# A change to a kernel

A Trainium2 kernel in Tile. Each change is traced through the code before it is run; then its result is given, and at the end why.

## The inputs

From the reference program:

~~~python
D_MODEL = 1024
BATCH = 1
SEQ = 256
DEPTH = 2
GRID_W = 64
CTX_LEN = 256
N_MIXERS = 2
N_POOL_GROUPS = 4
POOL_WINDOWS = (2, 4, 8, 16)
POOL_GROUP_DIM = D_MODEL // N_POOL_GROUPS
HEAD_DIM = 128
N_Q_HEADS = D_MODEL // HEAD_DIM
N_KV_HEADS = 2
Q_PER_KV = N_Q_HEADS // N_KV_HEADS
QKV_DIM = (N_Q_HEADS + 2 * N_KV_HEADS) * HEAD_DIM
ROPE_THETA = 10000.0
Q_BLOCK = 128
D_FF = 4 * D_MODEL
N_MOD = 6
EPS = 1e-6
N_POOL_LAYERS = (DEPTH + 1) // 2
N_ATTN_LAYERS = DEPTH // 2
DEPTH_2 = 4
N_MIXERS_2 = 3
HEAD_DIM_2 = 64
PLE_DIM = 256
D_FF_2 = 4 * D_MODEL
NORM_EPS = 1e-6
NEG_INF = -1e30
REL_BUCKETS = 32
REL_MAX_DIST = 128
REL_HEADS = D_MODEL // HEAD_DIM_2
DA_HEADS = D_MODEL // (2 * HEAD_DIM_2)
DA_IN = 3 * D_MODEL
NSA_HEADS = D_MODEL // HEAD_DIM_2
NSA_KV_GROUPS = 4
NSA_GROUP_SIZE = NSA_HEADS // NSA_KV_GROUPS
NSA_CMP_LEN = 32
NSA_CMP_STRIDE = 16
NSA_CMP_HIDDEN = 256
NSA_SEL_LEN = 64
NSA_TOP_N = 16
NSA_WINDOW = 512
NSA_Q_CHUNK = 64
NSA_FORCE_SCORE = 1e4
def setup_inputs(seed=0):
    out = dict(first_inputs(seed))
    for name, value in second_inputs(seed + 1).items():
        if name != "x":
            out[name + "_2"] = value
    return out
def setup_inputs(seed=0):
    import zlib
    import numpy as np
    out = dict(_drawn_inputs(seed))
    spreads = {}
    factors = {'g_q': 8.0, 'g_k': 8.0, 'da_subln_2': 3.255}
    for name, (base, spread) in spreads.items():
        noise = np.random.default_rng([zlib.crc32(name.encode()), seed]).standard_normal(out[name].shape)
        drawn = base * np.exp(spread * noise) if base else spread * noise
        out[name] = __import__('jax').numpy.asarray(drawn.astype(out[name].dtype))
    for name, factor in factors.items():
        out[name] = (out[name] * factor).astype(out[name].dtype)
    return out
~~~

## The kernel

This version passes the check below. Parts that the changes do not touch are left out, as marked.

~~~python
import math
from contextlib import ExitStack
import numpy as np
import concourse.bass as bass
import concourse.tile as tile
from concourse import mybir
from concourse._compat import with_exitstack
F32 = mybir.dt.float32
F32R = mybir.dt.float32r
BF16 = mybir.dt.bfloat16
AF = mybir.ActivationFunctionType
OP = mybir.AluOpType
AX = mybir.AxisListType
PSUM = bass.MemoryType.PSUM
P = 128
D = 1024
# ... lines 17 to 24 stand in the diff
        self.hi, self.lo, self.stream, self.index = hi, lo, stream, index
    def done(self):
        self.stream.done_units.add(self.index)
class Stream:
    def __init__(self, k):
        self.k, self.nc = k, k.nc
# ... lines 31 to 37 stand in the diff
    def add(self, src, units, split=True):
        b = len(self.blocks)
        self.blocks.append((src, split))
        self.open_units[b] = len(units)
# ... lines 42 to 66 stand in the diff
            if b >= RAW_BUFS and self.open_units[b - RAW_BUFS] > 0:
# ... lines 68 to 74 stand in the diff
            self.loaded += 1
    def split_one(self):
        i = self.split
        if i >= len(self.units):
# ... lines 79 to 87 stand in the diff
            return False
        v = self.raw[b]
        if split:
            v = v[:, u[0], u[1]]
            _, a, c = v.shape
            hi = self.k.base.tile([P, 1024], F32R, tag="wh", bufs=W_BUFS, name=f"wh{i}")
            lo = self.k.base.tile([P, 1024], F32R, tag="wl", bufs=W_BUFS, name=f"wl{i}")
            h3 = hi[:, :a * c].rearrange("p (a c) -> p a c", c=c)
            l3 = lo[:, :a * c].rearrange("p (a c) -> p a c", c=c)
# ... lines 97 to 102 stand in the diff
            self.ready[i] = v
        self.split += 1
        return True
    def get(self):
        i = self.cur
        while self.split <= i:
            assert self.split_one(), (i, self.split, self.done_front)
        self.cur += 1
        return self.ready.pop(i)
    def close_whole(self):
        i = self.cur - 1
        self.open_units[self.units[i][0]] -= 1
        self.done_units.add(i)
        self.pump_loads()
# ... lines 117 to 121 left out
def tile_net(ctx: ExitStack, tc: tile.TileContext, A, out, last="all"):
# ... lines 123 to 125 left out
    vec, act, pool_e, pe, sp = nc.vector, nc.scalar, nc.gpsimd, nc.tensor, nc.sync
    ctx.enter_context(tc.manual_schedule())
    base = k.base = ctx.enter_context(tc.tile_pool(name="base", bufs=1))
    psum = ctx.enter_context(tc.tile_pool(name="psum", bufs=1, space=PSUM))
    ws = Stream(k)
    uid = [0]
    def nm(s):
# ... lines 133 to 138 stand in the diff
        def step(self):
            if self.wait > 0:
                self.wait -= 1
                return
            try:
# ... lines 144 to 147 left out
    def start(gen):
        t = Task(gen)
        t.step()
        if t.live:
            bg.append(t)
        return t
    def finish(*tasks):
        for t in tasks:
            while t.live:
                t.wait = 0
                t.step()
            if t in bg:
                bg.remove(t)
    def tick():
        for t in list(bg):
# ... lines 163 to 169 stand in the diff
    def small(pool, cols, tag, bufs):
        return pool.tile([P, cols], F32, tag=tag, bufs=bufs, name=nm(tag))
    def mm3(ps, lh, ll, rh, rl, st, sp_):
        pe.matmul(ps, lh, rh, start=st, stop=False)
        pe.matmul(ps, lh, rl, start=False, stop=False)
        pe.matmul(ps, ll, rh, start=False, stop=sp_)
    cst = base.tile([P, A["consts"].shape[1]], F32, name="cst")
    sp.dma_start(cst, A["consts"])
    ident, tri, selx, selc = (cst[:, i * P:(i + 1) * P] for i in range(4))
# ... lines 179 to 182 left out
    ones = base.tile([P, P], F32, name="ones")
    vec.memset(ones, 1.0)
    mhalf = base.tile([P, 64], F32, name="mhalf")
    pool_e.memset(mhalf, -0.5)
    junk = base.tile([P, 1024], BF16, name="junk")
    def sumsq(dst, src):
        n = src.shape[-1]
        act.activation(junk[:, :n], src, AF.Square, scale=1.0 / 32, accum_out=dst)
    def rpow(dst, src):
        pool_e.tensor_tensor(out=dst, in0=src, in1=mhalf[:, :src.shape[-1]], op=OP.pow)
    X = [base.tile([P, D], F32, name=f"x{t}") for t in range(2)]
# ... lines 194 to 203 stand in the diff
    def plan_sq(w):
        ws.add_rows(w, 0, 4)
        ws.add_rows(w, 512, 4)
    plan_ada(0, range(12))
    plan_mlp(A["w_mlp_in"][0], A["w_mlp_out"][0], after=lambda fb: plan_ada(1, [fb - 1]) if 1 <= fb <= 4 else None)
    ws.add_pairs(wqkv, 1024, 1536, 2)
# ... lines 210 to 213 left out
    for i in range(4):
        if i % 3 == 0:
            w_in, w_out = A["da_w_in_2"][i // 3], A["da_w_out_2"][i // 3]
        elif i == 1:
# ... lines 218 to 220 left out
        if i == 1:
            for c0 in (1536, 1024, 2048):
                ws.add_cols(w_in, c0, c0 + 512, P)
            for j in range(2):
                ws.add_pairs(A["nsa_cmp_w1_2"][0, j], 0, 256, 4)
            ws.add_cols(w_in, 2560, 2608, 48)
            for c0 in (0, 512):
                ws.add_cols(w_in, c0, c0 + 512, P)
        else:
            if i == 2:
                ws.add_cols(w_in, 3072, 3088, 16)
            for r0 in (0, 512):
                ws.add_rows(w_in, r0, 4, 2048, 3072)
# ... lines 234 to 236 left out
        ws.add_rows(A["ple_w_2"][i], 0, 2)
        plan_mlp(A["mlp_w1_2"][i], A["mlp_w2_2"][i])
        plan_sq(A["ple_gate_w_2"][i])
    adas = ExitStack()
    adap = adas.enter_context(tc.tile_pool(name="adap", bufs=1, side="right"))
    blk1 = ExitStack()
    gt2pool = blk1.enter_context(tc.tile_pool(name="gt2pool", bufs=1, side="right"))
# ... lines 244 to 246 left out
    sil = adap.tile([P, 8, 32], F32, name="sil")
# ... lines 248 to 250 left out
    gT2 = base.tile([P, 4, 4, 8], F32, name="gT2")
    epsc = base.tile([P, 1], F32, name="epsc")
    vec.memset(epsc, EPS)
# ... lines 254 to 256 left out
    for t in range(2):
        sp.dma_start(X[t], A["x"][0, t * P:(t + 1) * P, :])
    for t in range(2):
        sp.dma_start(C[t], A["ctx"][0, t * P:(t + 1) * P, :])
    sp.dma_start(bts[0], A["b_ada"][0].rearrange("(b f) -> b f", f=512))
    sp.dma_start(emat, A["emat"])
    XC = X + C
    act.activation(cc[:, 1], cc[:, 0], AF.Tanh, scale=0.5)
    vec.scalar_tensor_tensor(cc[:, 2], cc[:, 1], 1.0, cc[:, 0], op0=OP.add, op1=OP.mult)
# ... lines 266 to 277 stand in the diff
        act.activation(m4, ps, AF.Copy)
        return m4
    def ada_rows(m4, sel):
        ps = bank("acc")
        pe.matmul(ps, sel, m4, start=True, stop=True)
# ... lines 283 to 287 left out
    def gain_row(pool, key, ap1d, tag="gain", bufs=2):
        t = pool.tile([P, D], F32, tag=tag, bufs=bufs, name=nm("gain"))
        sp.dma_start(t, bcast_row(ap1d, D))
        return t
    pre = ExitStack()
    prp = pre.enter_context(tc.tile_pool(name="pre", bufs=1))
# ... lines 294 to 297 left out
    pe.transpose(psg[:, :32], g32, ident[:32, :32])
# ... lines 299 to 302 left out
    pe.transpose(psg[:, :P], g128, ident)
    vec.tensor_copy(gT2.rearrange("p l j c -> p (l j c)"), psg[:, :P])
    ohr = prp.tile([32, 384], F32, name="ohr")
    sp.dma_start(ohr, A["ohr"])
    rel = base.tile([32, 16], F32, name="rel")
# ... lines 308 to 361 left out
    def stats(xt, pool, n=1):
# ... lines 363 to 366 left out
        vec.tensor_scalar(v, m, EPS, None, op0=OP.add)
# ... lines 368 to 376 left out
    for b in range(2):
        m4 = ada(0, 2 + b, ap)
        for s in range(2):
            sl = slice(b * 512, (b + 1) * 512)
# ... lines 381 to 392 left out
    for b in range(2):
        m4 = ada(0, 4 + b, ap)
        for s in range(2):
            sl = slice(b * 512, (b + 1) * 512)
# ... lines 397 to 427 left out
        vec.scalar_tensor_tensor(dst, ps, 1.0, g8.unsqueeze(2).to_broadcast([P, 8, 2]), op0=OP.add, op1=OP.mult)
    scale_col(cols[:, 1], ps_sc, gT1[:, 16:24])
    for b in range(2):
        m4 = ada(0, 10 + b, ap)
        for s in range(2):
            sl = slice(b * 512, (b + 1) * 512)
            vec.tensor_mul(GT2[s][:, sl], ada_rows(m4, (selx, selc)[s]), gpost2[:, sl])
    l0a.close()
    bts.append(adap.tile([12, 512], F32, tag="bt", bufs=1, name="bt1"))
    sp.dma_start(bts[1], A["b_ada"][1].rearrange("(b f) -> b f", f=512))
    def norm_T(xt, mk, hi, lo, tok, sc_col, sh_col, wait=0):
        r = stats(xt, base)
        xn = []
        for hf in range(2):
# ... lines 442 to 444 left out
        if wait:
            yield wait
        for hf in range(2):
# ... lines 448 to 454 left out
            sl = slice(hf * 4, hf * 4 + 4)
# ... lines 456 to 462 left out
    tp_ = tmp.enter_context(tc.tile_pool(name="l0n", bufs=1))
    for t in range(4):
        finish(start(norm_T(XC[t], lambda: tp_.tile([P, 512], F32, tag="n", bufs=6, name=nm("n")), hTh, hTl,
# ... lines 466 to 470 left out
    def act_split(ps, pool, n):
        r = pool.tile([P, 512], F32, tag="relu", bufs=1, name=nm("relu"))
        q = pool.tile([P, 512], F32, tag="sq", bufs=1, name=nm("sq"))
        hi = pool.tile([P, 512], F32R, tag="uh", bufs=n, name=nm("uh"))
        lo = pool.tile([P, 512], F32R, tag="ul", bufs=n, name=nm("ul"))
        act.activation(r, ps, AF.Relu)
        vec.scalar_tensor_tensor(q, ps, 0.0, r, op0=OP.max, op1=OP.mult)
# ... lines 478 to 481 left out
    for fb in range(8):
        U = []
# ... lines 484 to 493 left out
        for t in range(4):
            for hf in range(2):
                ps = bank("acc")
                sl = slice(hf * 512, (hf + 1) * 512)
# ... lines 498 to 522 left out
    l0m.close()
    if last == "l0":
        for t in range(2):
            sp.dma_start(out[0, t * P:(t + 1) * P, :], X[t])
            sp.dma_start(out[0, 256 + t * P:256 + (t + 1) * P, :], C[t])
        blk1.close()
        adas.close()
        return
    main = ctx.enter_context(tc.tile_pool(name="main", bufs=1))
    def w2():
        return main.tile([P, 512], F32, tag="w2", bufs=6, name=nm("w2"))
    def u2(dt=F32):
        return main.tile([P, 512], dt, tag="u", bufs=6, name=nm("u"))
    def xT():
        t = main.tile([P, 2, 8, T], F32R, tag="xT", bufs=2, name=nm("xT"))
        return t[:, 0], t[:, 1]
    TOK = [slice(t * P, (t + 1) * P) for t in range(2)]
    HF = [slice(h * 512, (h + 1) * 512) for h in range(2)]
    def rows_phase(n, lhs, on_tile, lead=LEAD, before=None):
        hi, lo = lhs
        acc, us = {}, []
        def do(t, i):
            if i == 0:
                acc[t] = [bank("acc"), bank("acc")]
            if before:
                before(t, i)
            u = us[i]
            for hf in range(2):
                mm3(acc[t][hf], hi[:, i, TOK[t]], lo[:, i, TOK[t]], u.hi[:, 0, HF[hf]], u.lo[:, 0, HF[hf]], i == 0, i == n - 1)
        tasks = [None, None]
# ... lines 553 to 561 stand in the diff
                tick()
# ... lines 563 to 599 stand in the diff
        for fb in range(8):
# ... lines 601 to 619 stand in the diff
                    if f % 2 == 0:
                        bk = bank("up")
                    for c in range(8):
                        mm3(bk[:, (f % 2) * T:(f % 2 + 1) * T], u.hi[:, c, :], u.lo[:, c, :], hi[:, c, :], lo[:, c, :], c == 0, c == 7)
                        if c == 3:
                            tick()
                    u.done()
                    if f % 2:
                        U.append(usplit(bk))
                    tick()
            def down(t, f, u):
                uh, ul = U[f // 2]
                o = (f % 2) * T + t * P
                if t not in acc:
                    acc[t] = [bank("acc"), bank("acc")]
# ... lines 635 to 641 stand in the diff
                    tick()
                    down(1, f, u)
                    u.done()
                    tick()
            else:
                us = [ws.get() for _ in range(4)]
                for t in range(2):
                    for f in range(4):
# ... lines 650 to 659 stand in the diff
        h, l = u2(F32R), u2(F32R)
        act.activation(r, ps, AF.Relu)
        vec.scalar_tensor_tensor(q, ps, 0.0, r, op0=OP.max, op1=OP.mult)
        act.activation(h, q, AF.Copy)
        vec.tensor_sub(l, q, h.bitcast(F32))
        return h, l
    hx, hc = xT(), xT()
    for t in range(4):
        dst, s = (hx, hc)[t // 2], t // 2
        finish(start(norm_T(XC[t], w2, dst[0], dst[1], TOK[t % 2],
                            lambda c: cols[:, 3, c, s:s + 1], lambda c: cols[:, 2, c, s:s + 1])))
    blk1.close()
    l1 = ExitStack()
    lp = l1.enter_context(tc.tile_pool(name="l1", bufs=1))
# ... lines 674 to 712 left out
    us = [ws.get() for _ in range(4)]
# ... lines 714 to 716 left out
        ps = acc[t]
# ... lines 718 to 730 left out
        tp = bank("tp", (P, 2, P))
# ... lines 732 to 735 left out
        (hi, lo), tt = src4[t]
# ... lines 737 to 749 left out
        for hf in range(2):
# ... lines 751 to 756 left out
        for hf in range(2):
# ... lines 758 to 775 left out
        tp = bank("tp", (P, 4, P))
# ... lines 777 to 787 left out
    def ada1(b):
        m4 = ada(1, b, main_m4)
        sl = HF[b % 2]
# ... lines 791 to 800 left out
        else:
            vec.tensor_mul(GT2l[:, sl], ada_rows(m4, selx), gpost2[:, sl])
    class M4:
        def tile(self, shape, dt, tag, bufs, name):
            return u2()
# ... lines 806 to 809 left out
    at = []
    ab = 4
    for t in range(2):
        finish(qtasks[t])
        for h in range(8):
            at.append(start(attn_task(h, t)))
            tick()
            if h % 2:
                ada1(ab)
                ab += 1
                tick()
    finish(*at)
    xt = xT()
    def chain1(t, ys):
        post(t, ys, GTr, epsc)
        yield 1
# ... lines 826 to 846 stand in the diff
            return
            yield
    ready = mlp(xt, ready, chain2)
    if last == "l1":
        finish(*ready)
        l1.close()
        adas.close()
# ... lines 854 to 860 stand in the diff
    def gain_of(i, j):
        g = b2.tile([P, D], F32, tag="gain", bufs=1, name=nm("gain"))
        sp.dma_start(g, bcast_row(A["norm_g_2"][i, j], D))
        return g
    def bias_pair(p):
        b = b2.tile([P, 2, T], F32, tag="bias", bufs=3, name=nm("bias"))
# ... lines 867 to 881 stand in the diff
        ps = bank(tag, (P, T))
        for c in range(8):
            mm3(ps, u.hi[:, c, :], u.lo[:, c, :], hi[:, c, :], lo[:, c, :], c == 0, c == 7)
            if c == 3:
                tick()
        u.done()
        return ps
    def softmax(s, bias, w, nm4, z4, j):
        for sl, bl, o in ((slice(0, 256), bias[:, 0:256], 1), (slice(256, 384), bias[:, 128:256], 0)) if bias.shape[-1] == T \
                else ((slice(0, 256), bias[:, 0:256], 1), (slice(256, 384), bias[:, 256:384], 0)):
            vec.tensor_tensor_reduce(out=w[:, sl], in0=s[:, sl], in1=bl, scale=-1.0, scalar=3e38, op0=OP.add, op1=OP.min,
                                     accum_out=nm4[:, j + o:j + o + 1])
            act.activation(w[:, sl], w[:, sl], AF.Exp, bias=nm4[:, j + o:j + o + 1], scale=-1.0,
                           accum_out=z4[:, j + o:j + o + 1])
    def scores(qT, kT, rows):
        s = bank("acc", (P, 384))
        pe.matmul(s[:, 0:256], qT[rows, 128:256], kT[rows, 0:256], start=True, stop=True)
        pe.matmul(s[:, 256:384], qT[rows, 0:128], kT[rows, 0:128], start=True, stop=True)
        return s
    def transposed(w, mk):
        tp = bank("tp", (P, 384))
        pe.transpose(tp[:, 0:128], w[:, 256:384], ident)
        pe.transpose(tp[:, 128:256], w[:, 0:128], ident)
        pe.transpose(tp[:, 256:384], w[:, 128:256], ident)
        pt = mk()
        act.activation(pt[:, :384], tp, AF.Copy)
        return pt
# ... lines 909 to 917 stand in the diff
            yield
# ... lines 919 to 932 stand in the diff
        def head(h, qT, kT):
            if h + 2 < 8:
                biases[h + 2] = bias_pair(h + 2)
# ... lines 936 to 954 stand in the diff
            pe.matmul(o[:, 1, :], pt[:, 128:256], v[0], start=True, stop=False)
            pe.matmul(o[:, 1, :], pt[:, 256:384], v[1], start=False, stop=True)
            m = small(pool, 4, "da_m", 4)
            on = w2()
            for t in range(2):
# ... lines 960 to 968 stand in the diff
            g = sg[:, 1, ia:ia + 1]
            act.activation(oT[0][:, h, :], tp, AF.Copy, scale=g)
            vec.scalar_tensor_tensor(oT[1][:, h, :], tp, g, oT[0][:, h, :].bitcast(F32), op0=OP.mult, op1=OP.subtract)
        for h in range(8):
            qk = []
            for R in (Rq, Rb):
                ps = cols_unit(xin[i])
                t_ = pool.tile([P, T], F32, tag="qk", bufs=6, name=nm("qk"))
                vec.tensor_mul(t_, ps, R)
                qk.append(t_)
                tick()
            heads.append(start(head(h, *qk)))
        return oT, heads
    def fox_attn(i, ready, pool):
        bf = pool.tile([P, 16], F32, tag="bf", bufs=1, name="bf")
        sp.dma_start(bf, bcast_row(A["fox_b_f_2"][0], 16))
        fu = ws.get()
        fg = bank("up", (P, 2, 16))
        z = small(pool, 32, "fz", 4).rearrange("p (t h) -> p t h", t=2)
        hi, lo = xin[i]
        def forget(t, j):
            if j:
# ... lines 991 to 1001 stand in the diff
        act.activation(e, e, AF.Exp, scale=-1.0)
        act.activation(e, e, AF.Ln, bias=1.0)
        vec.scalar_tensor_tensor(lf, z, 0.0, e, op0=OP.min, op1=OP.subtract)
        c_ps = bank("tp", (P, 2, 16))
        pe.matmul(c_ps[:, 0, :], tri, lf[:, 0, :], start=True, stop=True)
        pe.matmul(c_ps[:, 1, :], ones, lf[:, 0, :], start=True, stop=False)
        pe.matmul(c_ps[:, 1, :], tri, lf[:, 1, :], start=False, stop=True)
        cq = small(pool, 32, "fcq", 1).rearrange("p (t h) -> p t h", t=2)
# ... lines 1010 to 1012 left out
        pe.matmul(ct[:16, 128:256], lf[:, 0, :], ones, start=True, stop=False)
        pe.matmul(ct[:16, 128:256], lf[:, 1, :], tri, start=False, stop=True)
        nct = pool.tile([16, T], F32, tag="nct", bufs=1, name="nct")
        vec.tensor_scalar(nct, ct[:16, :], -1.0, None, op0=OP.mult)
        cd = dram.tile([16, T], F32, name="cd")
        act.dma_start(cd, nct)
        def decay_pair(p):
            b = b2.tile([P, 2, T], F32, tag="bias", bufs=3, name=nm("ck"))
# ... lines 1021 to 1025 left out
        def pair(f, qT, kT):
# ... lines 1027 to 1030 left out
            st = small(pool, 16, "fx_st", 4)
# ... lines 1032 to 1068 left out
    def nsa_attn(i, ready, pool, asc):
        hi, lo = xin[i]
# ... lines 1071 to 1076 left out
        Vs = [u2() for _ in range(2)]
        def put_keys(j, c, ps, Rb):
            for hf in range(2):
                vec.tensor_mul(KD[j][HALF[hf], 2 * c + hf, :], ps[HALF[hf], :], Rb[HALF[hf], :])
                act.dma_start(KD[j][HALF[1 - hf], 2 * c + hf, :], KD[j][HALF[hf], 2 * c + hf, :])
        def put_vals(j, c, ps):
            for t in range(2):
                act.activation(Vs[j][:, t * T + c * P:t * T + (c + 1) * P], ps[:, TOK[t]], AF.Copy, scale=rr[i][t])
        def keys_vals(j, lead):
            us = [ws.get() for _ in range(4)]
            bk = [bank("acc", (P, T)) for _ in range(4)]
            for t in range(2):
                if lead:
                    finish(ready[t])
                for f in range(4):
                    for c in range(8):
                        w, x = (us[f].hi[:, c, :], us[f].lo[:, c, :]), (hi[:, c, TOK[t]], lo[:, c, TOK[t]])
                        a, b = (w, x) if f < 2 else (x, w)
                        mm3(bk[f][:, TOK[t]], *a, *b, c == 0, c == 7)
                    if t:
                        us[f].done()
# ... lines 1098 to 1104 stand in the diff
        Ds = []
        dsc = ExitStack()
        dpool = dsc.enter_context(tc.tile_pool(name="nsad", bufs=1))
        for j in range(2):
            Dt = dpool.tile([P, 4, 18, 16], F32, tag="D", bufs=2, name=nm("D"))
            D3 = Dt.rearrange("p g a b -> p g (a b)")
            pool_e.memset(D3[:, :, 255:288], 0.0)
            for c in range(2):
                ps = cols_unit(xin[i])
                w = w2()[:, :T]
                vec.tensor_mul(w, ps, Rb)
# ... lines 1116 to 1119 left out
                tick()
            Ds.append(Dt)
        bk = keys_vals(1, False)
        for c in range(2):
            put_keys(1, c, bk[c], Rb)
            put_vals(1, c, bk[2 + c])
        gel = []
        for j in range(2):
            xh, xl = [], []
            for a in range(2):
                w = w2()
                vec.tensor_tensor(out=w.rearrange("p (j g n) -> p j g n", j=8, g=4),
                                  in0=Ds[j][:, :, a:a + 16, 0:16:2].rearrange("p g n j -> p j g n"),
                                  in1=peT[:, j, 8 * a:8 * a + 8].unsqueeze(2).unsqueeze(3).to_broadcast([P, 8, 4, 16]), op=OP.add)
                h, l = u2(F32R), u2(F32R)
# ... lines 1135 to 1165 left out
        ps = bank("tp", (P, 64))
        for m in range(2):
            pe.matmul(ps, kd[:, m].rearrange("p u d -> p (u d)"), gel[0][:, m, :], start=m == 0, stop=m == 1)
        kc = pool.tile([P, 64], F32, tag="kc", bufs=1, name="kc")
# ... lines 1170 to 1178 left out
        ps = bank("tp", (P, 4, 64))
# ... lines 1180 to 1185 left out
        ps = bank("up", (P, 2, 48))
# ... lines 1187 to 1191 left out
        act.activation(gts, gts, AF.Tanh, scale=0.5)
        vec.tensor_scalar(gts, gts, 1.0, 0.5, op0=OP.add, op1=OP.mult)
# ... lines 1194 to 1227 left out
        def pair(f, qT):
# ... lines 1229 to 1233 left out
            for c in range(2):
# ... lines 1235 to 1246 left out
                for j in range(2):
                    for sl, o in ((slice(0, 256), 1), (slice(256, 384), 0)):
                        vec.tensor_scalar(W[j][:, sl], W[j][:, sl], st[:, 8 + 2 * j + o:9 + 2 * j + o], None, op0=OP.mult)
                yield 2
                pts.append([transposed(w, u2) for w in W])
                yield 1
            finish(ctask[g])
            o = bank("up", (P, T))
            for c in range(2):
                h4 = (2 * f + c) % 4
                gs = slice(g * 64, (g + 1) * 64)
# ... lines 1258 to 1265 left out
        for f in range(8):
            ps = cols_unit(xin[i])
            t_ = late.tile([P, T], F32, tag="qk", bufs=4, name=nm("qk"))
            vec.tensor_mul(t_, ps, Rq)
            qs.append(t_)
            tick()
            if f % 2:
                ctask[f // 2] = start(compressed(f // 2, qs[f - 1:f + 1]))
                for e in (f - 1, f):
                    if tasks:
                        finish(tasks[-1])
                    tasks.append(start(pair(e, qs[e])))
                    if e < f or f == 7:
# ... lines 1279 to 1288 stand in the diff
            oT, tasks = nsa_attn(i, ready, pool, asc)
        else:
            oT, tasks = fox_attn(i, ready, pool)
        ecol = [small(base, 2, "ecol", 4) for _ in range(2)]
        box = {}
        def chain_mix(t, ys):
# ... lines 1295 to 1328 stand in the diff
            for hf in range(2):
# ... lines 1330 to 1336 stand in the diff
                tick()
        g3 = gain_of(i, 3)
        xr = {}
        def chain_mlp(t, ys):
# ... lines 1341 to 1349 stand in the diff
                w = w2()
                act.activation(w, ys[hf], AF.Tanh, scale=0.5)
                vec.scalar_tensor_tensor(w, w, 1.0, pp[t][:, HF[hf]], op0=OP.add, op1=OP.mult)
                vec.tensor_add(X[t][:, HF[hf]], X[t][:, HF[hf]], w)
# ... lines 1354 to 1369 stand in the diff
        if ready is None:
            return
def _bucket(d):
    n = np.maximum(d, 0)
    nf = np.maximum(n, 1).astype(np.float32)
    large = 16 + (np.log(nf / np.float32(16)) / np.float32(math.log(8)) * np.float32(16)).astype(np.int32)
    return np.where(n < 16, n, np.minimum(large, 31))
def _consts():
# ... lines 1378 to 1394 left out
    ident = np.eye(P, dtype=np.float32)
    tri = np.triu(np.ones((P, P), np.float32))
# ... lines 1397 to 1416 left out
    for g, w in enumerate((2, 4, 8, 16)):
        for i in range(T):
            lo, hi = max(i - w // 2, 0), min(i + w - w // 2, T)
# ... lines 1420 to 1429 left out
    arrays, A = {}, {}
# ... lines 1431 to 1433 left out
        A[name] = nc.dram_tensor(f"in_{name}_dram", a.shape, mybir.dt.from_np(a.dtype), kind="ExternalInput").ap()
    (shape, dtype), = outs
# ... lines 1436 to 1446 left out
~~~

## The check

Each version is built for the chip and then run in the instruction-level simulator with its race detector on. The run must end, and the outputs must be finite and agree with the reference within bounds. A version can fail by a data race, a semaphore race, a deadlock, NaN or inf, wrong values, a read of memory that it has not written, or a refusal by the build. The simulator fills memory that was never written with NaN and refuses most reads of bytes that still belong to an earlier tile. Tile gives a tile its slot at its first write; tiles of one tag take their slots in the order in which the code first writes them, while other ready work may be reordered; a deadlock over slots is found when the kernel is built.

## Change 1, to the kernel above

~~~diff
--- before.py
+++ after.py
@@ -17,8 +17,8 @@
 T = 256
 EPS = 1e-6
 NEG = -1e30
-RAW_BUFS = 3
-W_BUFS = 6
+RAW_BUFS = 4
+W_BUFS = 8
 LEAD = 4
 class Unit:
     def __init__(self, hi, lo, stream, index):
@@ -31,7 +31,8 @@
         self.blocks, self.units = [], []
         self.loaded = self.split = self.cur = 0
         self.done_units = set()
-        self.done_front = 0
+        self.done_front = self.nsplit = 0
+        self.split_ids = []
         self.raw = {}
         self.ready = {}
         self.open_units = {}
@@ -42,25 +43,34 @@
         for u in units:
             self.units.append((b, u, split))
     def add_rows(self, w, r0, n, c0=0, c1=D):
-        src = w[r0:r0 + n * P, c0:c1].rearrange("(k p) f -> p k f", p=P)
-        self.add(src, [(slice(j, j + 1), slice(0, c1 - c0)) for j in range(n)])
+        for r in range(0, n, 2):
+            m = min(2, n - r)
+            src = w[r0 + r * P:r0 + (r + m) * P, c0:c1].rearrange("(k p) f -> p k f", p=P)
+            self.add(src, [(slice(j, j + 1), slice(0, c1 - c0)) for j in range(m)])
     def add_cols(self, w, c0, c1, step):
-        src = w[:, c0:c1].rearrange("(k p) f -> p k f", p=P)
-        n = src.shape[1]
-        self.add(src, [(slice(0, n), slice(f, min(f + step, c1 - c0))) for f in range(0, c1 - c0, step)])
+        for b0 in range(c0, c1, 2 * step):
+            b1 = min(b0 + 2 * step, c1)
+            src = w[:, b0:b1].rearrange("(k p) f -> p k f", p=P)
+            n = src.shape[1]
+            self.add(src, [(slice(0, n), slice(f, min(f + step, b1 - b0))) for f in range(0, b1 - b0, step)])
     def add_cols_inter(self, w, starts, n):
-        at = len(self.units)
-        for c0 in starts:
-            self.add_cols(w, c0, c0 + n, P)
-        m = n // P
-        got = self.units[at:]
-        self.units[at:] = [got[b * m + f] for f in range(m) for b in range(len(starts))]
+        for b0 in range(0, n, 2 * P):
+            at = len(self.units)
+            for c0 in starts:
+                self.add_cols(w, c0 + b0, c0 + b0 + 2 * P, P)
+            got = self.units[at:]
+            self.units[at:] = [got[b * 2 + f] for f in range(2) for b in range(len(starts))]
     def add_pairs(self, w, c0, c1, kstep):
-        src = w[:, c0:c1].rearrange("(k p) f -> p k f", p=P)
-        n = src.shape[1]
-        self.add(src, [(slice(j, j + kstep), slice(0, c1 - c0)) for j in range(0, n, kstep)])
+        n = w.shape[0] // P
+        for k0 in range(0, n, 2 * kstep):
+            src = w[k0 * P:(k0 + 2 * kstep) * P, c0:c1].rearrange("(k p) f -> p k f", p=P)
+            self.add(src, [(slice(j, j + kstep), slice(0, c1 - c0)) for j in (0, kstep)])
     def add_whole(self, src):
         self.add(src, [None], split=False)
+    def ndone(self):
+        while self.done_front < len(self.split_ids) and self.split_ids[self.done_front] in self.done_units:
+            self.done_front += 1
+        return self.done_front
     def pump_loads(self):
         while self.loaded < len(self.blocks):
             b = self.loaded
@@ -68,7 +78,7 @@
                 return
             src, _ = self.blocks[b]
             _, a, c = src.shape
-            t = self.k.base.tile([P, 4096], F32, tag="raw", bufs=RAW_BUFS, name=f"raw{b}")
+            t = self.k.base.tile([P, 2048], F32, tag="raw", bufs=RAW_BUFS, name=f"raw{b}")
             v = t[:, :a * c].rearrange("p (a c) -> p a c", c=c)
             self.nc.sync.dma_start(v, src)
             self.raw[b] = v
@@ -79,9 +89,7 @@
             return False
         b, u, split = self.units[i]
         if split:
-            while self.done_front in self.done_units:
-                self.done_front += 1
-            if i - self.done_front >= W_BUFS:
+            if self.nsplit - self.ndone() >= W_BUFS:
                 return False
         self.pump_loads()
         if b not in self.raw:
@@ -97,6 +105,8 @@
             self.nc.scalar.activation(h3, v, AF.Copy)
             self.nc.vector.tensor_sub(l3, v, h3.bitcast(F32))
             self.ready[i] = Unit(h3, l3, self, i)
+            self.nsplit += 1
+            self.split_ids.append(i)
             self.open_units[b] -= 1
             self.pump_loads()
         else:
@@ -133,6 +143,7 @@
         uid[0] += 1
         return f"{s}_{uid[0]}"
     bg = []
+    hold = [0]
     class Task:
         def __init__(self, gen):
             self.gen, self.wait, self.live = gen, 0, True
@@ -163,7 +174,10 @@
             t.step()
             if not t.live:
                 bg.remove(t)
-        ws.split_one()
+        if hold[0]:
+            hold[0] -= 1
+        else:
+            ws.split_one()
     def bank(tag, shape=(P, 512)):
         bufs = {"acc": 4, "up": 2, "tp": 2}[tag]
         return psum.tile(list(shape), F32, tag=tag, bufs=bufs, name=nm(tag))
@@ -194,10 +208,14 @@
     wqkv, wo = A["w_qkv"][0], A["w_o"][0]
     def plan_ada(i, blocks):
         for b in blocks:
-            ws.add_whole(A["w_ada"][i][:, b * 512:(b + 1) * 512].rearrange("(k p) f -> p k f", p=P))
+            for r in range(2):
+                ws.add_whole(A["w_ada"][i][r * 512:(r + 1) * 512, b * 512:(b + 1) * 512].rearrange("(k p) f -> p k f", p=P))
     def plan_mlp(w1, w2, after=None):
         for fb in range(8):
-            ws.add_cols(w1, fb * 512, fb * 512 + 512, P)
+            if fb or after:
+                ws.add_cols(w1, fb * 512, fb * 512 + 512, P)
+            else:
+                ws.add_pairs(w1, 0, 512, 2)
             ws.add_rows(w2, fb * 512, 4)
             if after:
                 after(fb)
@@ -266,12 +284,13 @@
     vec.memset(sil, 0.0)
     vec.tensor_scalar(sil[:, :, 0:2], cc[:, 2], 0.5, None, op0=OP.mult)
     def ada(i, b, pool):
-        raw = ws.get()
         ps = bank("acc")
         for r in range(2):
+            raw = ws.get()
             for j in range(4):
-                kc = r * 4 + j
-                pe.matmul(ps[32 * j:32 * j + 32, :], sil[:, kc, :], raw[:, kc, :], start=r == 0, stop=r == 1 and j > 0)
+                pe.matmul(ps[32 * j:32 * j + 32, :], sil[:, r * 4 + j, :], raw[:, j, :], start=r == 0, stop=r == 1 and j > 0)
+            if r == 0:
+                ws.close_whole()
         pe.matmul(ps[0:32, :], emat[:, b, :], bts[i], start=False, stop=True)
         ws.close_whole()
         m4 = pool.tile([P, 512], F32, tag="m4", bufs=1, name=nm("m4"))
@@ -553,9 +572,9 @@
         for i in range(n):
             us.append(ws.get())
             do(0, i)
+            tick()
             if i == n - 1:
                 tasks[0] = start(on_tile(0, acc[0]))
-            tick()
             if i >= lead:
                 do(1, i - lead)
                 us[i - lead].done()
@@ -563,37 +582,42 @@
         for i in range(max(n - lead, 0), n):
             do(1, i)
             us[i].done()
-            if i < n - 1:
-                tick()
+            tick()
         tasks[1] = start(on_tile(1, acc[1]))
-        tick()
         return tasks
     def post(t, ys, gain, eps_ap):
         m = small(base, 2, "po_m", 4)
         v = small(base, 1, "po_v", 4)
         r = small(base, 1, "po_r", 4)
+        w = [w2(), w2()]
         for hf in range(2):
             sumsq(m[:, hf:hf + 1], ys[hf])
+            vec.tensor_mul(w[hf], ys[hf], gain[:, HF[hf]])
         vec.scalar_tensor_tensor(v, m[:, 0:1], m[:, 1:2], eps_ap, op0=OP.add, op1=OP.add)
         rpow(r, v)
         for hf in range(2):
-            w = w2()
-            vec.scalar_tensor_tensor(w, ys[hf], r, gain[:, HF[hf]], op0=OP.mult, op1=OP.mult)
-            vec.tensor_add(X[t][:, HF[hf]], X[t][:, HF[hf]], w)
+            vec.scalar_tensor_tensor(X[t][:, HF[hf]], w[hf], r, X[t][:, HF[hf]], op0=OP.mult, op1=OP.add)
     def to_T(t, dst, g8):
         hi, lo = dst
         for hf in range(2):
             ps = bank("tp", (P, 4, P))
             for j in range(4):
                 pe.transpose(ps[:, j, :], X[t][:, (hf * 4 + j) * P:(hf * 4 + j + 1) * P], ident)
-            sl = slice(hf * 4, hf * 4 + 4)
+            hold[0] += 1
             if g8 is None:
-                m = ps
+                sl = slice(hf * 4, hf * 4 + 4)
+                act.activation(hi[:, sl, TOK[t]], ps, AF.Copy)
+                vec.tensor_sub(lo[:, sl, TOK[t]], ps, hi[:, sl, TOK[t]].bitcast(F32))
             else:
-                m = w2().rearrange("p (j t) -> p j t", j=4)
-                vec.tensor_mul(m, ps, g8[:, sl].unsqueeze(2).to_broadcast([P, 4, P]))
-            act.activation(hi[:, sl, TOK[t]], m, AF.Copy)
-            vec.tensor_sub(lo[:, sl, TOK[t]], m, hi[:, sl, TOK[t]].bitcast(F32))
+                for j in range(4):
+                    c = hf * 4 + j
+                    act.activation(hi[:, c, TOK[t]], ps[:, j, :], AF.Copy, scale=g8[:, c:c + 1])
+                for j in range(4):
+                    c = hf * 4 + j
+                    vec.scalar_tensor_tensor(lo[:, c, TOK[t]], ps[:, j, :], g8[:, c:c + 1], hi[:, c, TOK[t]].bitcast(F32),
+                                             op0=OP.mult, op1=OP.subtract)
+            if hf == 0:
+                yield 1
     def mlp(xt, ready, on_tile):
         hi, lo = xt
         acc, tasks = {}, [None, None]
@@ -601,19 +625,33 @@
             U = []
             if fb == 0:
                 us = [ws.get() for _ in range(4)]
-                bk = [bank("up"), bank("up")]
+                U = [(u2(F32R), u2(F32R)) for _ in range(2)]
+                sqs = []
+                def sq_T(t):
+                    tp = bank("tp", (P, 4, P))
+                    for f in range(4):
+                        pe.transpose(tp[:, f, :], sqs[t][:, f * P:(f + 1) * P], ident)
+                    for p2 in range(2):
+                        src = tp[:, 2 * p2:2 * p2 + 2, :]
+                        h, l = (x.rearrange("p (f t) -> p f t", f=2)[:, :, TOK[t]] for x in U[p2])
+                        act.activation(h, src, AF.Copy)
+                        vec.tensor_sub(l, src, h.bitcast(F32))
                 for t in range(2):
                     finish(ready[t])
-                    for f in range(4):
-                        o = (f % 2) * T + t * P
-                        for c in range(8):
-                            mm3(bk[f // 2][:, o:o + P], us[f].hi[:, c, :], us[f].lo[:, c, :], hi[:, c, TOK[t]], lo[:, c, TOK[t]],
-                                c == 0, c == 7)
+                    ps = bank("up")
+                    for n in range(4):
+                        for j in range(2):
+                            c = 2 * n + j
+                            mm3(ps, hi[:, c, TOK[t]], lo[:, c, TOK[t]], us[n].hi[:, j, :], us[n].lo[:, j, :], c == 0, c == 7)
                         if t:
-                            us[f].done()
-                            if f % 2:
-                                U.append(usplit(bk[f // 2]))
+                            us[n].done()
+                        if t and n == 1:
+                            sq_T(0)
                         tick()
+                    r, q = w2(), w2()
+                    act.activation(r, ps, AF.Relu)
+                    vec.scalar_tensor_tensor(q, ps, 0.0, r, op0=OP.max, op1=OP.mult)
+                    sqs.append(q)
             else:
                 for f in range(4):
                     u = ws.get()
@@ -635,7 +673,17 @@
                 for hf in range(2):
                     mm3(acc[t][hf], uh[:, o:o + P], ul[:, o:o + P], u.hi[:, 0, HF[hf]], u.lo[:, 0, HF[hf]],
                         fb == 0 and f == 0, fb == 7 and f == 3)
-            if fb < 7:
+            if fb == 0:
+                us = [ws.get() for _ in range(4)]
+                for t in range(2):
+                    if t:
+                        sq_T(1)
+                    for f in range(4):
+                        down(t, f, us[f])
+                        if t:
+                            us[f].done()
+                        tick()
+            elif fb < 7:
                 for f in range(4):
                     u = ws.get()
                     down(0, f, u)
@@ -650,10 +698,8 @@
                         down(t, f, us[f])
                         if t:
                             us[f].done()
-                        if f < 3:
-                            tick()
+                        tick()
                     tasks[t] = start(on_tile(t, acc[t]))
-                    tick()
         return tasks
     def usplit(ps):
         r, q = w2(), w2()
@@ -826,21 +872,24 @@
         yield from norm_T(X[t], w2, xt[0], xt[1], TOK[t], lambda c: cols[:, 1, c, 0:1], lambda c: cols[:, 0, c, 0:1], wait=3)
     ready = rows_phase(8, oT, chain1)
     rr = [[None, None] for _ in range(4)]
+    rtask = {}
     xin = {}
     def mixer_in(i, t):
         if t == 0:
             xin[i] = xT()
-        to_T(t, xin[i], gT2[:, i, 0])
-        m = small(base, 1, "mi_m", 4)
-        r = small(base, 2, "mi_r", 4)
-        sumsq(m, X[t])
-        vec.tensor_scalar(m, m, EPS, None, op0=OP.add)
-        rpow(r[:, 0:1], m)
-        rr[i][t] = r[:, 0:1]
+        yield from to_T(t, xin[i], gT2[:, i, 0])
+        def rstd():
+            yield 3
+            m = small(base, 1, "mi_m", 4)
+            sumsq(m, X[t])
+            vec.tensor_scalar(m, m, EPS, None, op0=OP.add)
+            rpow(rr[i][t], m)
+        rr[i][t] = small(base, 2, "mi_r", 4)[:, 0:1]
+        rtask[i, t] = start(rstd())
     def chain2(t, ys):
         post(t, ys, GT2l, epsc)
-        yield 3
-        mixer_in(0, t)
+        yield 2
+        yield from mixer_in(0, t)
     if last == "l1":
         def chain2(t, ys):
             post(t, ys, GT2l, epsc)
@@ -854,7 +903,6 @@
         for t in range(2):
             sp.dma_start(out[0, t * P:(t + 1) * P, :], X[t])
         return
-    finish(*ready)
     l1.close()
     adas.close()
     b2 = ctx.enter_context(tc.tile_pool(name="b2", bufs=1))
@@ -867,15 +915,19 @@
         act.dma_start(b, biasd[2 * p:2 * p + 2].rearrange("h p j -> p h j"))
         return b
     def rstd_rows(i, pool):
-        ps = bank("tp", (P, T))
-        for t in range(2):
+        Rb = pool.tile([P, 2, T], F32, tag="Rb", bufs=1, name=nm("Rb"))
+        def task():
+            yield 4
+            finish(rtask[i, 0], rtask[i, 1])
             d = w2()
-            vec.tensor_scalar(d[:, :P], ident, rr[i][t], None, op0=OP.mult)
-            pe.matmul(ps[:, TOK[t]], ones, d[:, :P], start=True, stop=True)
-        Rb = pool.tile([P, 2, T], F32, tag="Rb", bufs=1, name=nm("Rb"))
-        act.activation(Rb[:, 0, :], ps, AF.Copy)
-        act.activation(Rb[:, 1, :], ps, AF.Copy, scale=0.125)
-        return Rb[:, 0, :], Rb[:, 1, :]
+            for t in range(2):
+                vec.tensor_scalar(d[:, TOK[t]], ident, rr[i][t], None, op0=OP.mult)
+            yield 1
+            ps = bank("tp", (P, T))
+            pe.matmul(ps, ones, d[:, :T], start=True, stop=True)
+            act.activation(Rb[:, 0, :], ps, AF.Copy)
+            act.activation(Rb[:, 1, :], ps, AF.Copy, scale=0.125)
+        return Rb[:, 0, :], Rb[:, 1, :], task
     def cols_unit(xt, tag="up"):
         hi, lo = xt
         u = ws.get()
@@ -909,9 +961,10 @@
     def put_oT(oT, f, ps):
         act.activation(oT[0][:, f, :], ps, AF.Copy)
         vec.tensor_sub(oT[1][:, f, :], ps, oT[0][:, f, :].bitcast(F32))
-    def v_phase(i, ready, before=None):
+    def v_phase(i, ready, rows, before=None):
         Vt = [[u2(), u2()] for _ in range(2)]
         def on_tile(t, acc):
+            finish(rtask[i, t])
             for hf in range(2):
                 act.activation(Vt[t][hf], acc[hf], AF.Copy, scale=rr[i][t])
             return
@@ -919,14 +972,18 @@
         def bef(t, j):
             if j == 0:
                 finish(ready[t])
+            if t and not j:
+                rows_task.append(start(rows()))
             if before:
                 before(t, j)
+        rows_task = []
         rows_phase(8, xin[i], on_tile, before=bef)
+        finish(*rows_task)
         return Vt
     HALF = [slice(0, 64), slice(64, 128)]
     def diff_attn(i, ia, ready, pool):
-        Vt = v_phase(i, ready)
-        Rb, Rq = rstd_rows(i, pool)
+        Rb, Rq, rows = rstd_rows(i, pool)
+        Vt = v_phase(i, ready, rows)
         oT = xT()
         heads = []
         biases = {h: bias_pair(h) for h in range(2)}
@@ -936,19 +993,21 @@
             b = biases[h]
             st = small(pool, 16, "da_st", 4)
             W = []
+            yield 1
             for c in range(2):
                 s = scores(qT, kT, HALF[c])
                 w = w2()
                 softmax(s, b[:, c, :], w, st[:, 0:4], st[:, 4:8], 2 * c)
                 W.append(w)
+                yield 1
             vec.reciprocal(st[:, 8:12], st[:, 4:8])
             vec.tensor_scalar(st[:, 10:12], st[:, 10:12], neglam[ia], None, op0=OP.mult)
             for sl, o in ((slice(0, 256), 1), (slice(256, 384), 0)):
                 vec.tensor_scalar(W[0][:, sl], W[0][:, sl], st[:, 8 + o:9 + o], None, op0=OP.mult)
                 vec.scalar_tensor_tensor(W[0][:, sl], W[1][:, sl], st[:, 10 + o:11 + o], W[0][:, sl], op0=OP.mult, op1=OP.add)
-            yield 4
+            yield 2
             pt = transposed(W[0], w2)
-            yield 2
+            yield 1
             o = bank("tp", (P, 2, P))
             v = [Vt[t][h // 4][:, (h % 4) * P:(h % 4 + 1) * P] for t in range(2)]
             pe.matmul(o[:, 0, :], pt[:, 0:128], v[0], start=True, stop=True)
@@ -960,9 +1019,10 @@
                 act.activation(on[:, t * P:(t + 1) * P], o[:, t, :], AF.Square, accum_out=m[:, t:t + 1])
             vec.tensor_scalar(m[:, 0:2], m[:, 0:2], 1.0 / P, EPS, op0=OP.mult, op1=OP.add)
             rpow(m[:, 2:4], m[:, 0:2])
+            yield 1
             for t in range(2):
                 vec.tensor_scalar(on[:, t * P:(t + 1) * P], o[:, t, :], m[:, 2 + t:3 + t], None, op0=OP.mult)
-            yield 2
+            yield 1
             tp = bank("tp", (P, T))
             for t in range(2):
                 pe.transpose(tp[:, TOK[t]], on[:, t * P:(t + 1) * P], ident)
@@ -991,11 +1051,18 @@
                 return
             for c in range(8):
                 mm3(fg[:, t, :], hi[:, c, TOK[t]], lo[:, c, TOK[t]], fu.hi[:, c, :], fu.lo[:, c, :], c == 0, c == 7)
-            vec.scalar_tensor_tensor(z[:, t, :], fg[:, t, :], rr[i][t], bf, op0=OP.mult, op1=OP.add)
             if t:
                 fu.done()
-        Vt = v_phase(i, ready, before=forget)
-        Rb, Rq = rstd_rows(i, pool)
+                zt.append(start(gates()))
+        def gates():
+            yield 5
+            for t in range(2):
+                finish(rtask[i, t])
+                vec.scalar_tensor_tensor(z[:, t, :], fg[:, t, :], rr[i][t], bf, op0=OP.mult, op1=OP.add)
+        zt = []
+        Rb, Rq, rows = rstd_rows(i, pool)
+        Vt = v_phase(i, ready, rows, before=forget)
+        finish(*zt)
         e = small(pool, 32, "fz", 4).rearrange("p (t h) -> p t h", t=2)
         lf = small(pool, 32, "fz", 4).rearrange("p (t h) -> p t h", t=2)
         vec.scalar_tensor_tensor(e, z, -1.0, z, op0=OP.mult, op1=OP.max)
@@ -1098,7 +1165,9 @@
                     tick()
             return bk
         bk = keys_vals(0, True)
-        Rb, Rq = rstd_rows(i, pool)
+        Rb, Rq, rows = rstd_rows(i, pool)
+        finish(*ready)
+        finish(start(rows()))
         for c in range(2):
             put_keys(0, c, bk[c], Rb)
             put_vals(0, c, bk[2 + c])
@@ -1279,10 +1348,23 @@
                         finish(tasks[-1])
         return oT, tasks
     def layer(i, ready):
-        finish(ready[0])
-        asc = ExitStack()
+        lay, asc, psc_ = ExitStack(), ExitStack(), ExitStack()
+        lpool = lay.enter_context(tc.tile_pool(name=f"lay{i}", bufs=1))
         pool = asc.enter_context(tc.tile_pool(name=f"mix{i}", bufs=1))
         g1 = gain_of(i, 1)
+        pT = [lpool.tile([P, 512], F32R, tag="pT", bufs=2, name=nm("pT")) for _ in range(2)]
+        def ple_in():
+            pt_ = w2()
+            act.dma_start(pt_.rearrange("p (t f) -> p t f", t=2), A["p_2"][i, 0].rearrange("(t p) f -> p t f", p=P))
+            yield 5
+            tp = bank("tp", (P, 2, T))
+            for c in range(2):
+                for t in range(2):
+                    pe.transpose(tp[:, c, TOK[t]], pt_[:, t * T + c * P:t * T + (c + 1) * P], ident)
+            src = tp.rearrange("p c t -> p (c t)")
+            act.activation(pT[0], src, AF.Copy)
+            vec.tensor_sub(pT[1], src, pT[0].bitcast(F32))
+        ple_task = start(ple_in())
         if i % 3 == 0:
             oT, tasks = diff_attn(i, i // 3, ready, pool)
         elif i == 1:
@@ -1295,34 +1377,29 @@
             post(t, ys, g1, epsc)
             if t == 0:
                 box["xt"] = xT()
-            yield 3
+            yield 2
             if last != f"m{i}":
-                to_T(t, box["xt"], gT2[:, i, 2])
-            m = small(base, 1, "mi_m", 4)
-            sumsq(m, X[t])
-            vec.tensor_scalar(ecol[t][:, 0:1], m, EPS, None, op0=OP.add)
-            vec.scalar_tensor_tensor(ecol[t][:, 1:2], ecol[t][:, 0:1], EPS, ecol[t][:, 0:1], op0=OP.mult, op1=OP.mult)
+                yield from to_T(t, box["xt"], gT2[:, i, 2])
+            def eps_col():
+                yield 3
+                m = small(base, 1, "mi_m", 4)
+                sumsq(m, X[t])
+                vec.tensor_scalar(ecol[t][:, 0:1], m, EPS, None, op0=OP.add)
+                vec.scalar_tensor_tensor(ecol[t][:, 1:2], ecol[t][:, 0:1], EPS, ecol[t][:, 0:1], op0=OP.mult, op1=OP.mult)
+            start(eps_col())
         def before(t, j):
             if t == 0:
                 finish(tasks[j])
         ready = rows_phase(8, oT, chain_mix, before=before)
-        asc.close()
         if last == f"m{i}":
             finish(*ready)
+            asc.close()
             for t in range(2):
                 sp.dma_start(out[0, t * P:(t + 1) * P, :], X[t])
             return None
-        psc_ = ExitStack()
+        asc.close()
         pool = psc_.enter_context(tc.tile_pool(name=f"ple{i}", bufs=1))
-        pt_ = w2()
-        act.dma_start(pt_.rearrange("p (t f) -> p t f", t=2), A["p_2"][i, 0].rearrange("(t p) f -> p t f", p=P))
-        tp = bank("tp", (P, 2, T))
-        for c in range(2):
-            for t in range(2):
-                pe.transpose(tp[:, c, TOK[t]], pt_[:, t * T + c * P:t * T + (c + 1) * P], ident)
-        ph, pl = u2(F32R), u2(F32R)
-        act.activation(ph, tp.rearrange("p c t -> p (c t)"), AF.Copy)
-        vec.tensor_sub(pl, tp.rearrange("p c t -> p (c t)"), ph.bitcast(F32))
+        finish(ple_task)
         pp = [pool.tile([P, D], F32, tag="pp", bufs=2, name=nm("pp")) for _ in range(2)]
         us = [ws.get() for _ in range(2)]
         for t in range(2):
@@ -1330,7 +1407,7 @@
                 ps = bank("up")
                 for c in range(2):
                     o = c * T + t * P
-                    mm3(ps, ph[:, o:o + P], pl[:, o:o + P], us[c].hi[:, 0, HF[hf]], us[c].lo[:, 0, HF[hf]], c == 0, c == 1)
+                    mm3(ps, pT[0][:, o:o + P], pT[1][:, o:o + P], us[c].hi[:, 0, HF[hf]], us[c].lo[:, 0, HF[hf]], c == 0, c == 1)
                     if t and hf:
                         us[c].done()
                 act.activation(pp[t][:, HF[hf]], ps, AF.Copy, scale=0.5)
@@ -1341,9 +1418,8 @@
             post(t, ys, g3, ecol[t][:, 1:2])
             if t == 0:
                 xr[0] = xT()
-            yield 3
-            to_T(t, xr[0], None)
-        finish(*ready)
+            yield 2
+            yield from to_T(t, xr[0], None)
         ready = mlp(box["xt"], ready, chain_mlp)
         def chain_ple(t, ys):
             for hf in range(2):
@@ -1354,16 +1430,16 @@
             if i == 3:
                 sp.dma_start(out[0, t * P:(t + 1) * P, :], X[t])
                 return
-            yield 3
-            mixer_in(i + 1, t)
+            yield 2
+            yield from mixer_in(i + 1, t)
         def before_ple(t, j):
             if j == 0:
                 finish(ready[t])
-        finish(ready[0])
         ready = rows_phase(8, xr[0], chain_ple, before=before_ple)
         if i == 3:
             finish(*ready)
         psc_.close()
+        lay.close()
         return ready
     for i in range(4):
         ready = layer(i, ready)
~~~

### Trace

**1.** The hunks, in order.
- `RAW_BUFS` 3→4 with raw tiles 4096→2048 columns. `W_BUFS` 6→8 for tags `wh`/`wl`.
- `split_ids`, `nsplit` and `ndone()` replace the unit-index window.
- `add_rows`, `add_cols`, `add_cols_inter`, `add_pairs` and `plan_ada` make half-size blocks. The first block of a later `plan_mlp` comes from `add_pairs`.
- `hold` makes `tick` skip a split.
- `ada` gets two raws. `rows_phase` ticks move.
- `post` uses two `w2` tiles. `to_T` becomes a generator scaling per column.
- `mlp` at fb 0 computes token-major and transposes in `sq_T`.
- `mixer_in` defers `rstd`. `rstd_rows` returns a task. Several `finish` calls go.
- `head` yields more often. Fox gates are deferred. `layer` gains pool `lay{i}`, `ple_in` and `eps_col`.

**2.** Block sizes.
- `add_rows`: 2×1024 = 2048.
- `add_cols` at step 128: 8×256 = 2048. Steps 48 and 16 clip through `min(b0 + 2 * step, c1)` to widths 48 and 16.
- `add_pairs(wqkv, 1024, 1536, 2)`: k0 = 0, 4, each block 4×512 = 2048, so four units of [2,512].
- `nsa_cmp_w1` with kstep 4: 8×256 = 2048.
- `plan_ada`: 4×512 = 2048.

All fit. Raw space goes from 48 to 32 KiB, `wh`+`wl` from 48 to 64 KiB, so these cancel. `lay{i}` adds 2×2 KiB. The total cannot be formed from the printed lines.

**3.** Can `assert self.split_one()` fire? The window is 8 split units not done.
- `rows_phase` holds us[0..4] at i=4, five units. Fox adds `fu`, six, and `fu.done()` comes at t=1, j=0.
- Each `mlp` group holds at most four.
- Raw: block b loads once block b−4 has no open units. A split unit is closed when split, a whole one by `close_whole`. `ada` closes r=0 before getting r=1.
- `add_cols_inter` interleaves one two-unit block per start, so two starts need two of four slots. Its callers are left out.

For in-order gets the assertion stays quiet.

**4.** `ada`: r=0 reads `raw[:, j, :]` of rows 0..511 with `sil` chunk j, and r=1 reads chunk 4+j. `start=r == 0` and the final `emat` matmul are as before. The values match.

**5.** `mlp` fb 0. `add_pairs(w1, 0, 512, 2)` makes unit n hold k-chunks 2n and 2n+1, and the code uses `c = 2 * n + j` with `us[n].hi[:, j, :]`, c = 0..7. The result is [token, 512]. `sq_T` transposes column group f into `tp[:, f, :]`; groups 2·p2 and 2·p2+1 go to `U[p2]` at f·T + t·P, which `down` reads at `(f % 2) * T + t * P`. `sq_T(0)` runs at t=1, n=1, before any down; `sq_T(1)` precedes `down(1, ...)`. Each `up` bank is emptied before the next reuse, and r with q makes two `w2` tiles. Layer 0 passes `after` and so keeps `add_cols`. The plan call for layer 1's MLP is left out.

**6.** `to_T` and `post`. Every printed caller says `yield from to_T(...)`. The low part has one PSUM input (`ps`), an SBUF scalar and SBUF `hi`, which is legal under the one-PSUM-input rule the Trainium skill gives on its PSUM page. `g8[:, c:c+1]` is [P,1], and lo = ps·g − hi is the old value. In `post`, ScalarE and VectorE both read the `ys` bank. The Trainium skill's PSUM page calls overlapping reads a collision, but Tile's bank tracking orders the pair. X = w·r + X is the same sum.

**7.** Is `xin[i]` set now that `finish(ready[0])` is gone? `rows_phase(8, xin[i], ...)` evaluates it before `bef` runs. The previous `tasks[0]` starts at i=7. One tick follows do(1,3), then four more follow do(1,4..7). `yield 2` is over by then and `mixer_in(…, 0)` assigns `xin` before its first yield. In layer 1's `mlp`, four ticks follow `tasks[0]`. Both suffice. `box["xt"]` and `xr[0]` are set in the first step of their chains.

**8.** Who writes `rr[i][t]` before each read? `rstd` does. `on_tile`, `gates` and the rows task each call `finish(rtask[i, ...])` first, and NSA runs `finish(start(rows()))` before `put_vals`. X[t] is not changed again before that layer's `chain_mix`. `eps_col` has no `finish`, but it waits three ticks and `mlp` supplies dozens before `chain_mlp` reads `ecol`.

**9.** `tick` walks `list(bg)` and calls `bg.remove(t)`. Could a nested `finish` remove a later entry and make that raise? `rtask[i, 1]` is appended when the chain of `ready[1]` ends, and the rows task and then `gates` are appended after it. The finished entries therefore stand earlier in the list, already visited, and removal is harmless.

**10.** `head` slots.
- Heads start four ticks apart. Scores now come one and two waits after the start. The exact meaning of a yield value in `step` is left out, so take either one tick or two per `yield 1`.
- `bias`, three slots: starting head h writes pair h+2 and needs pair h−1 read. Scores c=1 of head h−1 come at tick 2 or at the latest tick 4, before that start.
- `acc`: in the output `rows_phase`, acc[1] opens at i=4 after five ticks. Head 7's scores have run by tick 4, so no fifth bank is wanted.
- `tp`: `o` is now held over one yield. With offsets of four only one head holds it, leaving one slot for transients.
- `w2`: the slow reading gives 2+2+1 = 5 of 6. `qk`: at most four of 6.

**11.** Fox holds `fg` in one `up` bank until `gates`; nothing else in `v_phase` takes `up`, and `finish(*zt)` precedes the read of `z`. In `rstd_rows`, ones × [diag, diag] over 256 columns equals the two old matmuls.

**12.** Pools closed early. `l1.close()` comes with `chain2` pending, but `GT2l` was read in `post` in the first step, and the rest uses `base` and `main`. `asc.close()` leaves `chain_mix` with `base`, `main` and `psum` only. Order is lay, mix closed, ple closed, lay closed, so it nests. `pT` is written by `ple_in`, finished before the `pp` loop. `gain` with one slot: the reads of g1 are issued before g3's DMA.

**13.** No fault was found. The riskiest new access is `xin[i]` read before its chain is finished, closed by the five ticks after `tasks[0]` against `yield 2`. Next is the `bias` slot at head start, closed by four ticks per head. What remains open is SBUF space for 4 KiB more and the left-out plan lines. The forecast is a pass.

Verdict before the run: it passes the check (chance of passing: 82 in 100).

### Result

The version passed the check.

## Why change 1 passed

A near version read memory that it had not written, or went out of bounds:

~~~text
RuntimeError: Attempt to read data for sbuf tensor mi_r_1429_13607 (id: 1912) accessed memory that's potentially conflicting with
  - mi_r_726_6191 (line 185, id: 928)
~~~

From that version to this one:

~~~diff
--- before.py
+++ after.py
@@ -1052,9 +1052,16 @@
             for c in range(8):
                 mm3(fg[:, t, :], hi[:, c, TOK[t]], lo[:, c, TOK[t]], fu.hi[:, c, :], fu.lo[:, c, :], c == 0, c == 7)
-            vec.scalar_tensor_tensor(z[:, t, :], fg[:, t, :], rr[i][t], bf, op0=OP.mult, op1=OP.add)
             if t:
                 fu.done()
+                zt.append(start(gates()))
+        def gates():
+            yield 5
+            for t in range(2):
+                finish(rtask[i, t])
+                vec.scalar_tensor_tensor(z[:, t, :], fg[:, t, :], rr[i][t], bf, op0=OP.mult, op1=OP.add)
+        zt = []
         Rb, Rq, rows = rstd_rows(i, pool)
         Vt = v_phase(i, ready, rows, before=forget)
+        finish(*zt)
         e = small(pool, 32, "fz", 4).rearrange("p (t h) -> p t h", t=2)
         lf = small(pool, 32, "fz", 4).rearrange("p (t h) -> p t h", t=2)
~~~

The riskiest new read is that of `rr[i][t]`. `mixer_in` now assigns the handle with `small(base, 2, "mi_r", 4)[:, 0:1]`, but the only write is `rpow(rr[i][t], m)` inside `rstd`, behind `yield 3`. `finish(ready[t])` ends the mixer chain. It does not end `rstd`, which is a separate task in `rtask[i, t]`.

In the near version `bef` calls `finish(ready[0])` and then `forget(0, 0)`, which traces `vec.scalar_tensor_tensor(z[:, t, :], fg[:, t, :], rr[i][t], bf, ...)` on the spot. The tile has no first write yet, so its bytes still belong to an earlier `mi_r` tile. The message names this pair: a read of `mi_r_1429_13607` conflicts with `mi_r_726_6191`.

In the passing version the read sits in `gates`, after `finish(rtask[i, t])`, which forces the write to be traced first. `finish(*zt)` then completes `z` before `e` is formed. `on_tile` and the task of `rstd_rows` carry the same `finish`, and NSA runs that task before `put_vals`.

The deciding rule is the checker's stated one: a tile gets its slot at its first write, and most reads of bytes that still belong to an earlier tile are refused. The message shows it applied.

On a chip. No chip run of this version is shown, and a pass in the simulator leaves that open.

The trace in hindsight. The forecast was right. Step 8 decided it: it asks who writes `rr[i][t]` and closes each reader with `finish(rtask[i, ...])`, including `gates`. Step 11 adds `finish(*zt)` before the read of `z`. Recounted: five ticks follow `tasks[0]` in `rows_phase`, four in `mlp`; raw space is 48 to 32 KiB, `wh` with `wl` 48 to 64 KiB. Step 13 ranked `xin[i]` as riskiest, while the near version broke on `rr[i][t]`. Step 3 lacked the callers of `add_cols_inter`, step 5 a plan call, and step 10 the meaning of a yield value. The pass settles those and the SBUF space for the build and simulator.

To carry over. When a tile's handle is published at once but its write moves into a deferred task, check for every reader that this very task has been finished, or has had enough ticks to reach its write, before the read is traced; finishing the task that started it is not enough.
